# A change to a kernel

A Trainium2 kernel in Tile. Each change is traced through the code before it is run; then its result is given, and at the end why.

## The inputs

From the reference program:

~~~python
D_MODEL = 1024
BATCH = 1
SEQ = 1024
DEPTH = 1
CHUNK = 64
EPS = 1e-6
D_MIX = D_MODEL
CONV_K = 4
SSD_HEADS = 8
SSD_HEAD_DIM = 64
SSD_DIM = SSD_HEADS * SSD_HEAD_DIM
SSD_GROUPS = 2
SSD_STATE = 128
SSD_CONV_DIM = SSD_DIM + 2 * SSD_GROUPS * SSD_STATE
ATT_HEADS = 4
ATT_KV_HEADS = 2
ATT_HEAD_DIM = 64
ATT_DIM = ATT_HEADS * ATT_HEAD_DIM
ATT_KV_DIM = ATT_KV_HEADS * ATT_HEAD_DIM
WINDOW = 128
WIN_CHUNKS = WINDOW // CHUNK
GDN_HEADS = 4
GDN_HEAD_K = 64
GDN_HEAD_V = 64
GDN_KDIM = GDN_HEADS * GDN_HEAD_K
GDN_DIM = GDN_HEADS * GDN_HEAD_V
GDN_CONV_DIM = 2 * GDN_KDIM + GDN_DIM
FF = ((8 * D_MODEL // 3 + 255) // 256) * 256
IN_SIZES = (ATT_DIM, ATT_KV_DIM, ATT_KV_DIM,
            SSD_DIM, SSD_CONV_DIM, SSD_HEADS,
            GDN_CONV_DIM, GDN_DIM, GDN_HEADS, GDN_HEADS)
IN_COLS = sum(IN_SIZES)
kernel_name = "hybrid_ssd_swa_gdn_sandwich_block"
_drawn_inputs = setup_inputs
def setup_inputs(seed: int = 0) -> dict:
    key = jax.random.key(seed)
    ks = jax.random.split(key, 24)
    L = DEPTH
    def nrm(k, shape, scale):
        return jax.random.normal(k, shape, jnp.float32) * scale
    def gain(k, shape):
        return 1.0 + 0.05 * jax.random.normal(k, shape, jnp.float32)
    def dt_bias_init(k, shape):
        u = jax.random.uniform(k, shape, jnp.float32, math.log(1e-3), math.log(1e-1))
        dtv = jnp.exp(u)
        return dtv + jnp.log(-jnp.expm1(-dtv))
    def a_log_init(k, shape):
        return jnp.log(jax.random.uniform(k, shape, jnp.float32, 1.0, 16.0))
    return {
        "x": nrm(ks[0], (BATCH, SEQ, D_MODEL), 1.0),
        "pre_mix_norm": gain(ks[1], (L, D_MODEL)),
        "post_mix_norm": gain(ks[2], (L, D_MODEL)),
        "pre_ffn_norm": gain(ks[3], (L, D_MODEL)),
        "post_ffn_norm": gain(ks[4], (L, D_MODEL)),
        "w_in": nrm(ks[5], (L, D_MODEL, IN_COLS), D_MODEL ** -0.5),
        "w_out": nrm(ks[6], (L, D_MIX, D_MODEL), D_MIX ** -0.5),
        "attn_sinks": nrm(ks[7], (L, ATT_HEADS), 0.5),
        "ssd_conv_w": nrm(ks[8], (L, CONV_K, SSD_CONV_DIM), CONV_K ** -0.5),
        "ssd_conv_b": nrm(ks[9], (L, SSD_CONV_DIM), 0.01),
        "ssd_dt_bias": dt_bias_init(ks[10], (L, SSD_HEADS)),
        "ssd_A_log": a_log_init(ks[11], (L, SSD_HEADS)),
        "ssd_D": 1.0 + 0.1 * jax.random.normal(ks[12], (L, SSD_HEADS), jnp.float32),
        "ssd_norm_w": gain(ks[13], (L, SSD_DIM)),
        "gdn_conv_w": nrm(ks[14], (L, CONV_K, GDN_CONV_DIM), CONV_K ** -0.5),
        "gdn_dt_bias": dt_bias_init(ks[15], (L, GDN_HEADS)),
        "gdn_A_log": a_log_init(ks[16], (L, GDN_HEADS)),
        "gdn_norm_w": gain(ks[17], (L, GDN_HEAD_V)),
        "ffn_w_gate": nrm(ks[18], (L, D_MODEL, FF), D_MODEL ** -0.5),
        "ffn_w_up": nrm(ks[19], (L, D_MODEL, FF), D_MODEL ** -0.5),
        "ffn_w_down": nrm(ks[20], (L, FF, D_MODEL), FF ** -0.5),
    }
def setup_inputs(seed=0):
    import zlib
    import numpy as np
    out = dict(_drawn_inputs(seed))
    spreads = {}
    factors = {'attn_sinks': 64.0,
     'ssd_conv_b': 5.464,
     'gdn_dt_bias': 34.68,
     'gdn_norm_w': 3.663,
     'gdn_A_log': 8.0}
    for name, (base, spread) in spreads.items():
        noise = np.random.default_rng([zlib.crc32(name.encode()), seed]).standard_normal(out[name].shape)
        drawn = base * np.exp(spread * noise) if base else spread * noise
        out[name] = __import__('jax').numpy.asarray(drawn.astype(out[name].dtype))
    for name, factor in factors.items():
        out[name] = (out[name] * factor).astype(out[name].dtype)
    return out
~~~

## The kernel

This version passes the check below. Parts that the changes do not touch are left out, as marked.

~~~python
import math
from contextlib import ExitStack
import numpy as np
import concourse.bass as bass
import concourse.tile as tile
from concourse import mybir
F32 = mybir.dt.float32
F32R = mybir.dt.float32r
AF = mybir.ActivationFunctionType
ALU = mybir.AluOpType
PSUM = bass.MemoryType.PSUM
DRAM = bass.MemoryType.DRAM
AX = mybir.AxisListType.X
P = 128
SEQ = 1024
D = 1024
KB = D // P
HT = 512
NT = HT // P
FF = 2816
NF = FF // P
EPS = 1e-6
NEG = -1e30
CHUNKS = (5, 5, 4, 4, 4)
GT = 4
ACTS = 20
KQS = 3
SUBS = 2
SB = 2
EARLY = 2
CG = P // (GT * 16)
CW = 32 // CG
O_AQ, O_AK, O_AV, O_Z, O_X, O_DT, O_G, O_GZ, O_GB, O_GA = (
    0, 256, 384, 512, 1024, 2048, 2056, 2824, 3080, 3084)
INS = ["x", "pre_mix_norm", "post_mix_norm", "pre_ffn_norm", "post_ffn_norm", "w_in", "w_out",
# ... lines 36 to 38 left out
def shape_constants():
    i = np.arange(P)
    ident = np.eye(P, dtype=np.float32)
    upper = (i[:, None] <= i[None, :]).astype(np.float32)
    mask = np.where(i[:, None] <= i[None, :], 0.0, NEG).astype(np.float32)
    ones = np.ones((P, P), np.float32)
    sel = np.zeros((P, 12), np.float32)
    for h in range(12):
        sel[h, h] = sel[12 + h, h] = 1.0
    key = np.arange(2 * P) - P
    dist = np.abs(i[:, None] - key[None, :]).astype(np.float32)
    qc = i[:, None] // 64
    kc = key[None, :] // 64
    ok = (kc <= qc) & (kc >= qc - 2)
    tab = np.where(ok, -dist, NEG)
    return np.concatenate([ident, upper, ones, tab, mask, sel], axis=1).astype(np.float32)
def trunk(ctx, tc, a):
    nc = tc.nc
    dma = nc.sync.dma_start
    act = nc.scalar.activation
    vec, pool, pe = nc.vector, nc.gpsimd, nc.tensor
    stt = vec.scalar_tensor_tensor
    def f32(ap):
        return ap.bitcast(F32)
    perm = ctx.enter_context(tc.tile_pool(name="perm", bufs=1))
    wpool = ctx.enter_context(tc.tile_pool(name="wpool", bufs=3))
    hpool = ctx.enter_context(tc.tile_pool(name="hpool", bufs=1))
    npool = ctx.enter_context(tc.tile_pool(name="npool", bufs=4))
    small = ctx.enter_context(tc.tile_pool(name="small", bufs=3))
    dpool = ctx.enter_context(tc.tile_pool(name="dpool", bufs=1, space=DRAM))
    ps_mm = ctx.enter_context(tc.tile_pool(name="ps_mm", bufs=2, space=PSUM))
    ph1 = ExitStack()
    ps_gd = ph1.enter_context(tc.tile_pool(name="ps_gd", bufs=2, space=PSUM))
    ps_sd = ph1.enter_context(tc.tile_pool(name="ps_sd", bufs=2, space=PSUM))
    ps_at = ph1.enter_context(tc.tile_pool(name="ps_at", bufs=2, space=PSUM))
    banks = {"mm": ps_mm, "gd": ps_gd, "sd": ps_sd, "at": ps_at}
    jpool = [None, None]
    phase, cnt = [1], [0]
    def mx(name, stream="mm"):
        return banks[stream].tile([P, 512], F32, tag=stream, name=name)
    cst = perm.tile([P, 640], F32, name="cst")
    dma(cst[:, 0:128], a["consts"][:, 0:128])
    ident, upper, ones, neg_dist = cst[:, 0:128], cst[:, 128:256], cst[:, 256:384], cst[:, 384:640]
    mhalf = perm.tile([P, 8], F32, name="mhalf")
    pool.memset(mhalf, -0.5)
    ident_r = perm.tile([P, P], F32R, name="ident_r")
    mask_r = perm.tile([P, P], F32R, name="mask_r")
    sel_r = perm.tile([24, 12], F32R, name="sel_r")
    ncol = perm.tile([P, 24], F32, name="ncol")
    wconv = perm.tile([P, 14, 5], F32, name="wconv")
    row12 = perm.tile([P, 2, 12], F32, name="row12")
    dskip = perm.tile([P, 8], F32, name="dskip")
    sinks = perm.tile([P, 4], F32, name="sinks")
    arow = perm.tile([P, 12], F32, name="arow")
    def load_columns():
        nw = cpool.tile([P, HT + 3], F32, tag="cb", name="nw_in")
        pool.memset(nw[0:24, 0:P], 1.0)
        dma(nw[0:8, 0:P], a["pre_mix_norm"][0].rearrange("(k p) -> k p", p=P))
        dma(nw[8:16, 0:P], a["pre_ffn_norm"][0].rearrange("(k p) -> k p", p=P))
        dma(nw[18:22, 0:P], a["ssd_norm_w"][0].rearrange("(k p) -> k p", p=P))
        for i in range(4):
            dma(nw[22 + i // 2:23 + i // 2, (i % 2) * 64:(i % 2 + 1) * 64], a["gdn_norm_w"])
        pt = mx("pt_ncol", "gd")
        pe.transpose(pt[:, 0:24], nw[0:24, 0:P], ident[0:24, 0:24])
        vec.tensor_copy(ncol[:, 0:22], pt[:, 0:22])
        vec.tensor_scalar(ncol[:, 22:24], pt[:, 22:24], 0.5, None, op0=ALU.mult)
    def load_rest():
        dma(cst[:, 128:], a["consts"][:, 128:640])
        tmp = cpool.tile([P, HT + 3], F32, tag="cb", name="ctmp")
        dma(tmp[:, 0:140], a["consts"][:, 640:780])
        act(out=ident_r, in_=ident, func=AF.Copy)
        act(out=mask_r, in_=tmp[:, 0:128], func=AF.Copy)
        act(out=sel_r, in_=tmp[0:24, 128:140], func=AF.Copy)
        dma(row12[:, 0, 0:8], a["ssd_dt_bias"].to_broadcast([P, 8]))
        dma(row12[:, 0, 8:12], a["gdn_dt_bias"].to_broadcast([P, 4]))
        dma(row12[:, 1, 0:8], a["ssd_A_log"].to_broadcast([P, 8]))
        dma(row12[:, 1, 8:12], a["gdn_A_log"].to_broadcast([P, 4]))
        dma(dskip, a["ssd_D"].to_broadcast([P, 8]))
        dma(sinks, a["attn_sinks"].to_broadcast([P, 4]))
        act(out=arow, in_=row12[:, 1, :], func=AF.Exp)
        pt = mx("pt_conv", "gd")
        for nm, b0, c0 in (("gdn", 8, 0), ("gdn", 11, 384), ("ssd", 0, 0), ("ssd", 4, 512)):
            n = 3 if nm == "gdn" else 4
            cw = cpool.tile([P, HT + 3], F32, tag="cb", name=f"cw_{nm}{c0}")
            if nm == "gdn":
                pool.memset(cw[0:5, 0:n * P], 0.0)
            dma(cw[0:4, 0:n * P], a[f"{nm}_conv_w"][0][:, c0:c0 + n * P])
            if nm == "ssd":
                dma(cw[4:5, 0:n * P], a["ssd_conv_b"][:, c0:c0 + n * P])
            for b in range(n):
                c = 5 * (b0 + b)
                pe.transpose(pt[:, c:c + 5], cw[0:5, b * P:(b + 1) * P], ident[0:5, 0:5])
        act(out=wconv.rearrange("p b k -> p (b k)"), in_=pt[:, 0:70], func=AF.Copy, scale=0.5)
    def bc(ap, n):
        return ap[:, :, None].to_broadcast([ap.shape[0], ap.shape[1], n])
    def rsq(v, n, stream="mm"):
        r = small.tile([P, 8], F32, tag=f"rsq_{stream}", name="rsq")
        pool.tensor_tensor(r[:, 0:n], v, mhalf[:, 0:n], op=ALU.pow)
        return r[:, 0:n]
    def piece(name, parts, kb, zero_to=None):
        out = []
        with tc.high_priority():
            for k0 in range(0, kb, 4):
                n = min(4, kb - k0)
                raw = wpool.tile([P, 4, P], F32, tag="wr", name=f"wr_{name}{k0}")
                if zero_to is not None:
                    pool.memset(raw[:, :, zero_to:], 0.0)
                for lo, src in parts:
                    dma(raw[:, 0:n, lo:lo + src.shape[1]],
                        src[k0 * P:(k0 + n) * P].rearrange("(k p) c -> p k c", p=P))
                hi = wpool.tile([P, 4, P], F32R, tag="wh", name=f"wh_{name}{k0}")
                lo_ = wpool.tile([P, 4, P], F32R, tag="wl", name=f"wl_{name}{k0}")
                act(out=hi[:, 0:n], in_=raw[:, 0:n], func=AF.Copy)
                cnt[0] += 1
                eng = pool if phase[0] == 1 and cnt[0] % 2 else vec
                eng.tensor_tensor(lo_[:, 0:n], raw[:, 0:n], f32(hi[:, 0:n]), op=ALU.subtract)
                out += [(hi[:, k], lo_[:, k]) for k in range(n)]
        return out
    def gemm(ps, wp, hl):
        for k, ((whi, wlo), (hi, lo)) in enumerate(zip(wp, hl)):
            pe.matmul(ps, whi, hi, start=k == 0, stop=False)
            pe.matmul(ps, whi, lo, start=False, stop=False)
            pe.matmul(ps, wlo, hi, start=False, stop=k == len(wp) - 1)
    def split_alloc(name, hp):
        return [(hp.tile([P, HT], F32R, tag="hhi", name=f"hhi_{name}{k}", bufs=KB),
                 hp.tile([P, HT], F32R, tag="hlo", name=f"hlo_{name}{k}", bufs=KB))
                for k in range(KB)]
    def split_T(name, nats, t0, out, wcols, streams=("mm",)):
        n = len(nats)
        s = slice(t0 * P, (t0 + n) * P)
        for i, k0 in enumerate(range(0, KB, NT // n)):
            p = mx(f"tp_{name}{t0}{k0}", streams[i % len(streams)])
            for e in range(NT // n):
                for j in range(n):
                    c = (n * e + j) * P
                    pe.transpose(p[:, c:c + P], nats[j][:, (k0 + e) * P:(k0 + e + 1) * P], ident)
            for e in range(NT // n):
                k = k0 + e
                w = ncol[:, wcols + k:wcols + k + 1]
                q = p[:, n * e * P:n * (e + 1) * P]
                act(out=out[k][0][:, s], in_=q, func=AF.Copy, scale=w)
                stt(out=out[k][1][:, s], in0=q, scalar=w, in1=f32(out[k][0][:, s]),
                    op0=ALU.mult, op1=ALU.subtract)
    def rms_scale(t_nat):
        ss = small.tile([P, 2], F32, tag="ss", name="ss")
        for g in range(2):
            junk = jpool[0].tile([P, 512], mybir.dt.bfloat16, tag=jpool[1], name="junk", bufs=1)
            act(out=junk, in_=t_nat[:, g * 512:(g + 1) * 512], func=AF.Square,
                accum_out=ss[:, g:g + 1])
        return mean_rsq(ss, "mm")
    def mean_rsq(ss, name):
        v = small.tile([P, 1], F32, tag="ssv", name="ssv")
        vec.tensor_tensor(v, ss[:, 0:1], ss[:, 1:2], op=ALU.add)
        vec.tensor_scalar(v, v, 1.0 / D, EPS, op0=ALU.mult, op1=ALU.add)
        return rsq(v, 1)
    w_in = a["w_in"][0]
    x_in = a["x"][0]
    mixd = [dpool.tile([P, D], F32, name=f"mixd{t}") for t in range(2 * NT)]
    x1d = [dpool.tile([P, D], F32, name=f"x1d{t}") for t in range(2 * NT)]
    apool = ph1.enter_context(tc.tile_pool(name="apool", bufs=ACTS))
    kqpool = ph1.enter_context(tc.tile_pool(name="kqpool", bufs=KQS))
    hsm = ph1.enter_context(tc.tile_pool(name="hsm", bufs=2))
    cpool = ph1.enter_context(tc.tile_pool(name="cpool", bufs=2))
    mpool = ph1.enter_context(tc.tile_pool(name="mpool", bufs=1))
    stp = ph1.enter_context(tc.tile_pool(name="stp", bufs=1))
    jpool[:] = [cpool, "junk"]
    carry = stp.tile([P, 14, 3], F32, name="carry")
    S_bd = stp.tile([P, 2, P], F32, name="S_bd")
    pool.memset(S_bd, 0.0)
    ssd_st = stp.tile([P, 8, 64], F32, name="ssd_st")
    def load_norm(h):
        hT = None
        xts = []
        with tc.high_priority():
            for t in range(NT):
                xt = npool.tile([P, D], F32, tag="nat", name=f"x_{h}{t}")
                r0 = h * HT + t * P
                dma(xt, x_in[r0:r0 + P])
                xts.append(xt)
        step = 2 if h == 0 else NT
        for t0 in range(0, NT, step):
            nats = []
            for xt in xts[t0:t0 + step]:
                r = rms_scale(xt)
                vec.tensor_scalar(xt, xt, r, None, op0=ALU.mult)
                nats.append(xt)
            if t0 == 0:
                if h == 0:
                    load_columns()
                hT = split_alloc(f"a{h}", hpool)
            split_T(f"a{h}", nats, t0, hT, 0, ("gd", "sd", "at", "mm") if h == 0 else ("mm",))
        return hT
    def proj(h, hT, name, parts, zero_to=None):
        wp = piece(f"{name}{h}", parts, KB, zero_to)
        ps = ps_mm.tile([P, HT], F32, tag="mm", name=f"mm_{name}{h}")
        gemm(ps, wp, hT)
        return ps
    def conv_block(h, hT, name, col, b, out):
        ps = proj(h, hT, name, [(0, w_in[:, col:col + P])])
        cb = cpool.tile([P, HT + 3], F32, tag="cb", name=f"cb_{name}{h}")
        if h == 0:
            pool.memset(cb[:, 0:3], 0.0)
        else:
            pool.tensor_copy(cb[:, 0:3], carry[:, b, :])
        act(out=cb[:, 3:], in_=ps, func=AF.Copy)
        if h == 0:
            pool.tensor_copy(carry[:, b, :], cb[:, HT:HT + 3])
        u = out
        act(out=u, in_=ps, func=AF.Identity, scale=wconv[:, b, 3:4], bias=wconv[:, b, 4:5])
# ... lines 248 to 252 left out
        stt(out=out, in0=th, scalar=1.0, in1=u, op0=ALU.add, op1=ALU.mult)
    def gate_block(h, hT, name, col, out):
        ps = proj(h, hT, name, [(0, w_in[:, col:col + P])])
        th = cpool.tile([P, HT + 3], F32, tag="cb", name=f"gth_{name}{h}")[:, 0:HT]
        act(out=th, in_=ps, func=AF.Tanh, scale=0.5)
        stt(out=out, in0=th, scalar=1.0, in1=ps, op0=ALU.add, op1=ALU.mult)
    def ablk(name):
        return apool.tile([P, HT], F32, tag="act", name=name)
    def decay_block(h, hT):
        ps = proj(h, hT, "dt", [(0, w_in[:, O_DT:O_DT + 8]), (8, w_in[:, O_GA:O_GA + 4]),
                                (12, w_in[:, O_GB:O_GB + 4])], zero_to=16)
        dT = cpool.tile([P, HT + 3], F32, tag="cb", name=f"dT{h}")[0:16, 0:HT]
# ... lines 265 to 269 left out
        def sm(name, c=12, dt=F32):
            return hsm.tile([P, NT, c], dt, tag=name, name=f"{name}{h}")
        def tmp(name):
            return hsm.tile([P, NT, 12], F32, tag=name, name=f"{name}{h}", bufs=1)
# ... lines 274 to 277 left out
        vec.tensor_scalar(beta, beta, 1.0, 0.5, op0=ALU.add, op1=ALU.mult)
        ay = tmp("ay")
        stt(out=ay, in0=y, scalar=-1.0, in1=y, op0=ALU.mult, op1=ALU.max)
# ... lines 281 to 283 left out
        vec.tensor_scalar(d, e, 2.0, None, op0=ALU.add)
        vec.reciprocal(d, d)
        s = tmp("s")
        vec.tensor_tensor(s, e, d, op=ALU.mult)
        z = tmp("z")
        vec.tensor_tensor(z, s, s, op=ALU.mult)
# ... lines 290 to 293 left out
        stt(out=q, in0=q, scalar=1.0, in1=s, op0=ALU.add, op1=ALU.mult)
        vec.tensor_scalar(y, y, 0.0, None, op0=ALU.max)
        sp = sm("sp")
        stt(out=sp, in0=q, scalar=2.0, in1=y, op0=ALU.mult, op1=ALU.add)
        da = tmp("da")
        stt(out=da, in0=sp, scalar=-1.0, in1=arow[:, None, :].to_broadcast([P, NT, 12]),
            op0=ALU.mult, op1=ALU.mult)
# ... lines 301 to 306 left out
        cs = tmp("cs")
# ... lines 308 to 312 left out
        vec.tensor_tensor(dec, tot3, cs, op=ALU.subtract)
# ... lines 314 to 316 left out
        chl = hsm.tile([P, NT, 24], F32R, tag="chl", name=f"chl{h}", bufs=1)
# ... lines 318 to 322 left out
        csT = hsm.tile([24, HT], F32R, tag="csT", name=f"csT{h}")
# ... lines 324 to 338 left out
    def gdn_pre(h, t, sc, kq):
        n = f"{h}{t}"
        E = mpool.tile([P, 4, P], F32, tag="gE", name=f"gE{n}")
        decay_mats(sc, t, 8, 4, E, f"g{n}")
        tsl = slice(t * P, (t + 1) * P)
# ... lines 344 to 348 left out
        kn = mpool.tile([P, 256], F32, tag="kn", name=f"kn{n}", bufs=GT)
        act(out=kn, in_=pk[:, 0:256], func=AF.Copy)
        sq = mpool.tile([P, HT], F32, tag="sq", name=f"sq{n}").rearrange("p (a b) -> p a b", a=8)
        act(out=sq.rearrange("p a b -> p (a b)"), in_=pk, func=AF.Square)
        def s4(tag, c=4):
            return mpool.tile([P, c], F32, tag=tag, name=f"{tag}{n}", bufs=GT + 1)
        ssq = s4("ssq", 8)
        vec.tensor_reduce(ssq, sq, axis=AX, op=ALU.add)
        vec.tensor_scalar(ssq, ssq, EPS, None, op0=ALU.add)
# ... lines 358 to 365 left out
        Wn = mpool.tile([P, 4, P], F32, tag="Wn", name=f"Wn{n}", bufs=GT)
        QK = mpool.tile([P, 4, P], F32, tag="QK", name=f"QK{n}", bufs=GT)
# ... lines 368 to 372 left out
        for e in range(2):
            for b in range(2):
                hh = 2 * b + e
                stt(out=Wn[:, hh, :], in0=g4[e][:, b, 0], scalar=nbR2[:, hh:hh + 1],
                    in1=E[:, hh, :], op0=ALU.mult, op1=ALU.mult)
            vec.tensor_tensor(QK[:, e::2, :], g4[e][:, :, 1], E[:, e::2, :], op=ALU.mult)
        return dict(n=n, kn=kn, rq=rq, rinv=rinv, bR2=bR2, bR2d=bR2d, Wn=Wn, QK=QK, kq=kq,
                    tsl=tsl, t=t, h=h, sc=sc)
    def gdn_diag(grp, name):
        cd = dpool.tile([GT, 4, 4, 32, 32], F32, tag="cd", name=f"cd{name}", bufs=2)
        for i, g in enumerate(grp):
            for b in range(4):
                s = slice(b * 32, (b + 1) * 32)
                dma(cd[i, :, b].rearrange("h j i -> j h i"), g["Wn"][s, :, s])
        W = mpool.tile([P, D], F32, tag="Wst", name=f"Wst{name}").rearrange("p (j i) -> p j i", j=32)
        src = cd.rearrange("t h b j i -> (t h b) (j i)")
        for c in range(CG):
            dma(W[c::CG].rearrange("p j i -> p (j i)"), src)
        pool.memset(W.rearrange("p j i -> p (j i)")[:, 0:1024:33], 1.0)
        T = mpool.tile([P, CW, 32], F32, tag="Tst", name=f"Tst{name}")
        dma(T, a["tinit"].rearrange("p (c j) -> p c j", c=CW))
        pr = mpool.tile([P, HT], F32, tag="sq", name=f"Tpr{name}").rearrange("p (c j) -> p c j", c=CW)
        cuts = [slice(c, c + CW // SUBS) for c in range(0, CW, CW // SUBS)]
        for i in range(1, 32):
            for c in cuts:
                vec.tensor_tensor(pr[:, c, 0:i + 1], T[:, c, 0:i + 1],
                                  W[:, None, 0:i + 1, i].to_broadcast([P, CW // SUBS, i + 1]),
                                  op=ALU.mult)
            for c in cuts:
                vec.tensor_reduce(T[:, c, i], pr[:, c, 0:i + 1], axis=AX, op=ALU.add)
        vd = dpool.tile([GT, 4, P, 32], F32, tag="vd", name=f"vd{name}", bufs=2)
        dma(vd.rearrange("t h (q c) j -> (t h q) (c j)", c=CW), T.rearrange("p c j -> p (c j)"))
        return vd
    def gdn_inv(g, vd, i):
        n = g["n"]
        Wn = g["Wn"]
        Vd = mpool.tile([P, 4, 32], F32, tag="Vd", name=f"Vd{n}")
        dma(Vd, vd[i].rearrange("h p j -> p h j"))
        V = mpool.tile([P, 4, P], F32, tag="V", name=f"V{n}")
        pool.memset(V, 0.0)
        T64 = mpool.tile([64, 4, 64], F32, tag="T64", name=f"T64{n}")
        pool.memset(T64, 0.0)
        T2 = mpool.tile([P, 4, 32], F32, tag="T2", name=f"T2{n}")
        for b in range(4):
            s = slice(b * 32, (b + 1) * 32)
            pool.tensor_copy(V[s, :, s], Vd[s])
        vec.transpose(T2, Vd)
        pool.tensor_copy(T64[0:32, :, 0:32], T2[0:32])
        pool.tensor_copy(T64[32:64, :, 32:64], T2[32:64])
        p1 = mx(f"lx{n}", "gd")
        x1 = p1[:, 0:128].rearrange("p (h c) -> p h c", h=4)
        X = mpool.tile([P, 4, 32], F32, tag="X32", name=f"X32{n}")
        for A in (0, 64):
            B = A + 32
# ... lines 427 to 432 left out
        for A in (0, 64):
            B = A + 32
# ... lines 435 to 444 left out
        X6 = mpool.tile([P, 4, 64], F32, tag="X64", name=f"X64{n}")
# ... lines 446 to 451 left out
    def gdn_scan(g, vT, gzT):
        n, t, tsl, sc, kq = g["n"], g["t"], g["tsl"], g["sc"], g["kq"]
        first = g["h"] == 0 and t == 0
        egc = bc(sc["ecs"][:, t, 8:12], 64)
        def t256(tag):
            return mpool.tile([P, 4, 64], F32, tag=tag, name=f"{tag}{n}")
# ... lines 458 to 507 left out
        s4 = small.tile([P, 4], F32, tag="gs4", name=f"gs4{n}")
        vec.tensor_reduce(s4, sq, axis=AX, op=ALU.add)
        rq2 = small.tile([P, 4], F32, tag="grq2", name=f"grq2{n}")
        pool.tensor_tensor(rq2, g["rq"], g["rq"], op=ALU.mult)
        vec.tensor_tensor(s4, s4, rq2, op=ALU.mult)
        vec.tensor_scalar(s4, s4, 1.0 / 64.0, EPS, op0=ALU.mult, op1=ALU.add)
        r = rsq(s4, 4, "gd")
        cm = small.tile([P, 4], F32, tag="gcm", name=f"gcm{n}")
        pool.tensor_tensor(cm, r, g["rq"], op=ALU.mult)
        vec.tensor_tensor(oo, oo, bc(cm, 64), op=ALU.mult)
        pool.tensor_tensor(oo, oo, gz, op=ALU.mult)
        dma(mixd[g["h"] * NT + t][:, 768:1024], oo.rearrange("p h d -> p (h d)"))
    def ssd_tile(h, t, g, sc, xT, BT, CT, zT):
        n = f"{h}{t}{g}"
        first, last = h == 0 and t == 0, h == 1 and t == NT - 1
        tsl = slice(t * P, (t + 1) * P)
        hs = slice(4 * g, 4 * g + 4)
        def s256(tag, bufs=SB):
            return mpool.tile([P, 4, 64], F32, tag=tag, name=f"{tag}{n}", bufs=bufs)
        def v4(ap):
            return ap.rearrange("p (h d) -> p h d", h=4)
        E = mpool.tile([P, 4, P], F32, tag="sE", name=f"sE{n}", bufs=2)
# ... lines 530 to 537 left out
        bn = mpool.tile([P, P], F32, tag="bn", name=f"bn{n}", bufs=SB)
# ... lines 539 to 568 left out
        vec.tensor_tensor(y, yd, xd, op=ALU.add)
        vec.tensor_tensor(y, y, zn, op=ALU.mult)
        ss = small.tile([P, 1], F32, tag="sss", name=f"sss{n}")
# ... lines 572 to 574 left out
        vec.tensor_scalar(y, y, r, None, op0=ALU.mult)
        dma(mixd[h * NT + t][:, 256 + g * 256:512 + g * 256], y.rearrange("p h d -> p (h d)"))
    def att_tile(h, t, kv, aq, ak, av, prev):
        n = f"{h}{t}{kv}"
        first = h == 0 and t == 0
        tsl = slice(t * P, (t + 1) * P)
        k0 = P if first else 0
        rows = slice(kv * 64, (kv + 1) * 64)
        hs = slice(2 * kv, 2 * kv + 2)
        def s2(tag):
            return small.tile([P, 2], F32, tag=tag, name=f"{tag}{n}", bufs=2)
        sc_ = mpool.tile([P, 2, 2 * P], F32, tag="asc", name=f"asc{n}", bufs=2)
# ... lines 587 to 600 left out
        m, nm, es, sm = s2("am"), s2("anm"), s2("aes"), s2("asm")
        vec.tensor_reduce(m, sc_[:, :, k0:], axis=AX, op=ALU.max)
        stt(out=m, in0=m, scalar=0.125, in1=sinks[:, hs], op0=ALU.mult, op1=ALU.max)
# ... lines 604 to 609 left out
        vec.tensor_tensor(sm, sm, es, op=ALU.add)
        vec.reciprocal(sm, sm)
        pT = mpool.tile([P, 2, 2, P], F32, tag="apT", name=f"apT{n}")
        kts = [1] if first else [0, 1]
        pp = mx(f"tp_p{n}", "at").rearrange("p (k e l) -> p k e l", k=2, e=2)
# ... lines 615 to 629 left out
        o = mpool.tile([P, 2, 64], F32, tag="aout", name=f"aout{n}", bufs=1)
# ... lines 631 to 634 left out
    def half(h, hT, before_att):
        sc = decay_block(h, hT)
        kq = [kqpool.tile([P, 2, HT], F32, tag="kq", name=f"kq{h}{b}") for b in range(2)]
        for b in range(2):
            conv_block(h, hT, f"gk{b}", O_G + 256 + b * P, 10 + b, kq[b][:, 0])
            conv_block(h, hT, f"gq{b}", O_G + b * P, 8 + b, kq[b][:, 1])
        vT, gzT = [], []
        grp = [gdn_pre(h, t, sc, kq) for t in range(NT)]
        vd = gdn_diag(grp, f"{h}")
        for b in range(2):
            vT.append(ablk(f"gv{h}{b}"))
            conv_block(h, hT, f"gv{b}", O_G + 512 + b * P, 12 + b, vT[b])
        for b in range(2):
            gzT.append(ablk(f"gz{h}{b}"))
            gate_block(h, hT, f"gz{b}", O_GZ + b * P, gzT[b])
        for t in range(NT):
            gdn_inv(grp[t], vd, t)
            gdn_scan(grp[t], vT, gzT)
        for g in range(2):
            blk = {}
            for nm, b in (("B", 4 + g), ("C", 6 + g), ("x0", 2 * g), ("x1", 2 * g + 1)):
                blk[nm] = ablk(f"{nm}{h}{g}")
                conv_block(h, hT, f"{nm}{g}", O_X + b * P, b, blk[nm])
            for b in range(2):
                blk[f"z{b}"] = ablk(f"z{b}{h}{g}")
                gate_block(h, hT, f"z{b}{g}", O_Z + (2 * g + b) * P, blk[f"z{b}"])
            for t in range(NT):
                ssd_tile(h, t, g, sc, (blk["x0"], blk["x1"]), blk["B"], blk["C"],
                         (blk["z0"], blk["z1"]))
        aq = []
        for b in range(2):
            ps = proj(h, hT, f"aq{b}", [(0, w_in[:, b * 64:b * 64 + 64]),
                                        (64, w_in[:, 128 + b * 64:192 + b * 64])])
            aq.append(ablk(f"aq{h}{b}"))
            act(out=aq[b], in_=ps, func=AF.Copy)
        ps = proj(h, hT, "ak", [(0, cols(O_AK))])
        ak = ablk(f"ak{h}")
        act(out=ak, in_=ps, func=AF.Copy)
        ps = proj(h, hT, "av", [(0, cols(O_AV))])
        avT = cpool.tile([P, HT + 3], F32, tag="cb", name=f"avT{h}")[:, 0:HT]
        act(out=avT, in_=ps, func=AF.Copy)
        p = mx(f"tp_av{h}")
        for t in range(NT):
            pe.transpose(p[:, t * P:(t + 1) * P], avT[:, t * P:(t + 1) * P], ident)
        av = ablk(f"av{h}").rearrange("p (t c) -> p t c", t=NT)
        act(out=av, in_=p.rearrange("p (t c) -> p t c", t=NT), func=AF.Copy)
        nxt = before_att()
        for t in range(NT):
            for kv in range(2):
                att_tile(h, t, kv, aq, ak, av, att_prev[0])
        att_prev[0] = (ak, av)
        return nxt
    def post(name, h, t, outT, wrow, res_src, sink, tpool, tag, streams):
        tsl = slice(t * P, (t + 1) * P)
        r0 = h * NT + t
        pp, ss2 = [], small.tile([P, 2], F32, tag="ss2", name=f"ss2{name}{t}")
        for g in range(2):
            p = mx(f"tp_o{name}{t}{g}", streams[(2 * t + g) % len(streams)])
            for c in range(4):
                pe.transpose(p[:, c * P:(c + 1) * P], outT[4 * g + c][:, tsl], ident)
            junk = jpool[0].tile([P, 512], mybir.dt.bfloat16, tag=jpool[1], name="junko", bufs=1)
            act(out=junk, in_=p, func=AF.Square, accum_out=ss2[:, g:g + 1])
            pp.append(p)
        r = mean_rsq(ss2, name)
        xt = npool.tile([P, D], F32, tag="nat", name=f"res{name}{t}")
        dma(xt, res_src(r0))
        for g in range(2):
            s = slice(g * 512, (g + 1) * 512)
            tm = tpool.tile([P, 512], F32, tag=tag, name=f"otm{name}{t}{g}", bufs=2)
            stt(out=tm, in0=pp[g], scalar=r, in1=wrow[g], op0=ALU.mult, op1=ALU.mult)
            vec.tensor_tensor(xt[:, s], xt[:, s], tm, op=ALU.add)
        dma(sink(r0), xt)
        return xt
    def out_proj(h, mpool_, opool, tag, obufs, streams):
        mT = split_alloc(f"m{h}", mpool_)
        nats = []
        for t in range(NT):
            mt = npool.tile([P, D], F32, tag="nat", name=f"mixn{h}{t}")
            dma(mt, mixd[h * NT + t])
            nats.append(mt)
        split_T(f"m{h}", nats, 0, mT, 16, streams)
        outT = []
        for b in range(8):
            wp = piece(f"wo{h}{b}", [(0, a["w_out"][0][:, b * P:(b + 1) * P])], KB)
            ps = ps_mm.tile([P, HT], F32, tag="mm", name=f"mm_o{h}{b}")
            gemm(ps, wp, mT)
            o = opool.tile([P, HT], F32, tag=tag, name=f"oT{h}{b}", bufs=obufs)
            act(out=o, in_=ps, func=AF.Copy)
            outT.append(o)
        row = []
        for g in range(2):
            r = opool.tile([P, HT], F32, tag=tag, name=f"pm_row{h}{g}", bufs=obufs)
            dma(r, a["post_mix_norm"][:, g * HT:(g + 1) * HT].to_broadcast([P, HT]))
            row.append(r)
        return outT, row
    def ffn_in(h, x1_tile, hp, streams):
        hT = split_alloc(f"f{h}", hp)
        x1 = []
        for t in range(NT):
            xt = x1_tile(t)
            r = rms_scale(xt)
            vec.tensor_scalar(xt, xt, r, None, op0=ALU.mult)
            x1.append(xt)
        split_T(f"f{h}", x1, 0, hT, 8, streams)
        return hT
    def x_rows(r):
        return x_in[r * P:(r + 1) * P]
    hT = load_norm(0)
    load_rest()
    hT = half(0, hT, lambda: load_norm(1))
    half(1, hT, lambda: None)
    outT0, row0 = out_proj(0, hpool, apool, "act", ACTS, ("mm",))
    h2 = [ffn_in(0, lambda t: post("o0", 0, t, outT0, row0, x_rows, lambda r: x1d[r], cpool, "cb",
                                   ("sd",)), hpool, ("mm",))]
    ph1.close()
    phase[0] = 2
    ph2 = ctx.enter_context(tc.tile_pool(name="ph2", bufs=1, reuse_waits="tile"))
    banks["tp"] = ctx.enter_context(tc.tile_pool(name="ps_tp", bufs=2, space=PSUM, reuse_waits="tile"))
    banks["f"] = ctx.enter_context(tc.tile_pool(name="ps_f", bufs=4, space=PSUM, reuse_waits="tile"))
    jpool[:] = [ph2, "junk"]
    wg, wu, wd = a["ffn_w_gate"][0], a["ffn_w_up"][0], a["ffn_w_down"][0]
    def gate_up(f, hs):
        c = slice(f * P, (f + 1) * P)
        n = f"{f}_{hs[0]}"
        gp = piece(f"g{n}", [(0, wg[:, c])], KB)
        up = piece(f"u{n}", [(0, wu[:, c])], KB)
        for h in hs:
            pg = mx(f"fg{f}{h}", "f")
            gemm(pg, gp, h2[h])
            pu = mx(f"fu{f}{h}", "f")
            gemm(pu, up, h2[h])
            sg = ph2.tile([P, HT], F32, tag="sg", name=f"sg{f}{h}", bufs=2)
            act(out=sg, in_=pg, func=AF.Silu)
            vec.tensor_tensor(sg, sg, pu, op=ALU.mult)
            hi = ph2.tile([P, HT], F32R, tag="fhi", name=f"fhi{f}{h}", bufs=2 * max(CHUNKS))
            lo = ph2.tile([P, HT], F32R, tag="flo", name=f"flo{f}{h}", bufs=2 * max(CHUNKS))
            act(out=hi, in_=sg, func=AF.Copy)
            vec.tensor_tensor(lo, sg, f32(hi), op=ALU.subtract)
            fT[h].append((hi, lo))
    def down(ci, f0, nf, b, hs):
        dp = piece(f"d{ci}{b}_{hs[0]}", [(0, wd[f0 * P:(f0 + nf) * P, b * P:(b + 1) * P])], nf)
        for h in hs:
            ps = mx(f"mm_d{ci}{b}{h}")
            gemm(ps, dp, fT[h])
            if ci == 0:
                act(out=acc[h][b], in_=ps, func=AF.Copy)
            else:
                vec.tensor_tensor(acc[h][b], acc[h][b], ps, op=ALU.add)
    fT = [[], []]
    for f in range(0, EARLY):
        gate_up(f, (0,))
    outT1, row1 = out_proj(1, ph2, ph2, "oT", 10, ("tp",))
    h2.append(ffn_in(1, lambda t: post("o1", 1, t, outT1, row1, x_rows, lambda r: x1d[r], ph2, "otm",
                                       ("tp",)), ph2, ("tp",)))
    pf_row = []
    for g in range(2):
        r = ph2.tile([P, HT], F32, tag=f"pf{g}", name=f"pf_row{g}")
        dma(r, a["post_ffn_norm"][:, g * HT:(g + 1) * HT].to_broadcast([P, HT]))
        pf_row.append(r)
    acc = [[ph2.tile([P, HT], F32, tag=f"acc{h}{b}" if h == 0 else "oT", name=f"acc{h}{b}",
                     bufs=1 if h == 0 else 10) for b in range(8)] for h in range(2)]
    for f in range(EARLY, CHUNKS[0]):
        gate_up(f, (0,))
    for f in range(CHUNKS[0]):
        gate_up(f, (1,))
    f0 = 0
    for ci, nf in enumerate(CHUNKS):
        if ci > 0:
            fT = [[], []]
            for f in range(f0, f0 + nf):
                gate_up(f, (0, 1))
        last = ci == len(CHUNKS) - 1
        for hs in ((0,), (1,)) if last else ((0, 1),):
            for b in range(8):
                down(ci, f0, nf, b, hs)
        f0 += nf
    out = a["out"][0]
    for h in range(2):
        for t in range(NT):
            post(f"f{h}", h, t, acc[h], pf_row, lambda r: x1d[r],
                 lambda r: out[r * P:(r + 1) * P], ph2, "otm", ("tp", "tp", "f", "f"))
def kernel(**inputs):
    import concourse.bacc as bacc
    from concourse.bass_utils import run_bass_kernel_spmd
    nc = bacc.Bacc("TRN2", target_bir_lowering=False, num_devices=1)
    arrays, args = {}, {}
    def add(name, arr):
        arr = np.ascontiguousarray(arr)
        arrays[f"in_{name}_dram"] = arr
        args[name] = nc.dram_tensor(f"in_{name}_dram", arr.shape, mybir.dt.from_np(arr.dtype),
                                    kind="ExternalInput").ap()
    for name in INS:
        add(name, inputs[name])
    add("consts", shape_constants())
    tinit = np.zeros((P, CW, 32), np.float32)
    for p in range(P):
        for c in range(CW):
            tinit[p, c, (p % CG) * CW + c] = 1.0
    add("tinit", tinit.reshape(P, CW * 32))
    args["out"] = nc.dram_tensor("out_0_dram", (1, SEQ, D), F32, kind="ExternalOutput").ap()
    with tile.TileContext(nc, schedule_with_timeline_sim=True) as tc:
        with ExitStack() as ctx:
            trunk(ctx, tc, args)
    r = run_bass_kernel_spmd(nc, [arrays], core_ids=[0])
    return r.results[0]["out_0_dram"]
~~~

## The check

Each version is built for the chip and then run in the instruction-level simulator with its race detector on. The run must end, and the outputs must be finite and agree with the reference within bounds. A version can fail by a data race, a semaphore race, a deadlock, NaN or inf, wrong values, a read of memory that it has not written, or a refusal by the build. The simulator fills memory that was never written with NaN and refuses most reads of bytes that still belong to an earlier tile. Tile gives a tile its slot at its first write; tiles of one tag take their slots in the order in which the code first writes them, while other ready work may be reordered; a deadlock over slots is found when the kernel is built. The race detector takes semaphore waits and drains, with what follows from them, as order. Queue order serves between TensorE's matmuls and transposes, except in the row-tile case below; on another engine it does not order a compute instruction's write after an earlier compute instruction's read, whatever the distance. It also counts as data races, when nothing orders them, two engines on one PSUM bank and 32-partition quadrant, reads included; two matmuls from different row tiles of one tiling mode into one bank and quadrant; and two Pool instructions in which different Q7 cores both read or both write the same 16 partitions, the cores being counted from each operand's start partition. A wait on an engine's compute instruction covers its earlier compute instructions. Most reads of SBUF or PSUM bytes last written under another tensor's name are refused, padding included.

## Change 1, to the kernel above

~~~diff
--- before.py
+++ after.py
@@ -21,13 +21,13 @@
 NF = FF // P
 EPS = 1e-6
 NEG = -1e30
-CHUNKS = (5, 5, 4, 4, 4)
+CHUNKS = (4, 4, 4, 3, 3, 4)
 GT = 4
 ACTS = 20
 KQS = 3
-SUBS = 2
 SB = 2
 EARLY = 2
+WS = 9
 CG = P // (GT * 16)
 CW = 32 // CG
 O_AQ, O_AK, O_AV, O_Z, O_X, O_DT, O_G, O_GZ, O_GB, O_GA = (
@@ -62,6 +62,7 @@
         return ap.bitcast(F32)
     perm = ctx.enter_context(tc.tile_pool(name="perm", bufs=1))
     wpool = ctx.enter_context(tc.tile_pool(name="wpool", bufs=3))
+    wsp = [None]
     hpool = ctx.enter_context(tc.tile_pool(name="hpool", bufs=1))
     npool = ctx.enter_context(tc.tile_pool(name="npool", bufs=4))
     small = ctx.enter_context(tc.tile_pool(name="small", bufs=3))
@@ -146,14 +147,26 @@
                 for lo, src in parts:
                     dma(raw[:, 0:n, lo:lo + src.shape[1]],
                         src[k0 * P:(k0 + n) * P].rearrange("(k p) c -> p k c", p=P))
-                hi = wpool.tile([P, 4, P], F32R, tag="wh", name=f"wh_{name}{k0}")
-                lo_ = wpool.tile([P, 4, P], F32R, tag="wl", name=f"wl_{name}{k0}")
+                hi = wsp[0].tile([P, 4, P], F32R, tag="wh", name=f"wh_{name}{k0}")
+                lo_ = wsp[0].tile([P, 4, P], F32R, tag="wl", name=f"wl_{name}{k0}")
                 act(out=hi[:, 0:n], in_=raw[:, 0:n], func=AF.Copy)
                 cnt[0] += 1
                 eng = pool if phase[0] == 1 and cnt[0] % 2 else vec
                 eng.tensor_tensor(lo_[:, 0:n], raw[:, 0:n], f32(hi[:, 0:n]), op=ALU.subtract)
                 out += [(hi[:, k], lo_[:, k]) for k in range(n)]
         return out
+    def row_piece(name, src, hi, lo):
+        with tc.high_priority():
+            raw = wpool.tile([P, 4, P], F32, tag="wr", name=f"wr_{name}").rearrange("p a b -> p (a b)")
+            dma(raw, src)
+            act(out=hi, in_=raw, func=AF.Copy)
+            vec.tensor_tensor(lo, raw, f32(hi), op=ALU.subtract)
+        return hi, lo
+    def gemm_rows(ps, hl, wp, tsl):
+        for k, ((hi, lo), (whi, wlo)) in enumerate(zip(hl, wp)):
+            pe.matmul(ps, hi[:, tsl], whi, start=k == 0, stop=False)
+            pe.matmul(ps, hi[:, tsl], wlo, start=False, stop=False)
+            pe.matmul(ps, lo[:, tsl], whi, start=False, stop=k == len(wp) - 1)
     def gemm(ps, wp, hl):
         for k, ((whi, wlo), (hi, lo)) in enumerate(zip(wp, hl)):
             pe.matmul(ps, whi, hi, start=k == 0, stop=False)
@@ -171,7 +184,7 @@
             for e in range(NT // n):
                 for j in range(n):
                     c = (n * e + j) * P
-                    pe.transpose(p[:, c:c + P], nats[j][:, (k0 + e) * P:(k0 + e + 1) * P], ident)
+                    pe.transpose(p[:, c:c + P], nats[j](k0 + e), ident)
             for e in range(NT // n):
                 k = k0 + e
                 w = ncol[:, wcols + k:wcols + k + 1]
@@ -179,6 +192,10 @@
                 act(out=out[k][0][:, s], in_=q, func=AF.Copy, scale=w)
                 stt(out=out[k][1][:, s], in0=q, scalar=w, in1=f32(out[k][0][:, s]),
                     op0=ALU.mult, op1=ALU.subtract)
+    def cols_of(xt):
+        return lambda k: xt[:, k * P:(k + 1) * P]
+    def halves_of(o):
+        return lambda k: o[k // 4][:, k % 4 * P:(k % 4 + 1) * P]
     def rms_scale(t_nat):
         ss = small.tile([P, 2], F32, tag="ss", name="ss")
         for g in range(2):
@@ -195,6 +212,7 @@
     x_in = a["x"][0]
     mixd = [dpool.tile([P, D], F32, name=f"mixd{t}") for t in range(2 * NT)]
     x1d = [dpool.tile([P, D], F32, name=f"x1d{t}") for t in range(2 * NT)]
+    wsp[0] = ph1.enter_context(tc.tile_pool(name="wsp1", bufs=3))
     apool = ph1.enter_context(tc.tile_pool(name="apool", bufs=ACTS))
     kqpool = ph1.enter_context(tc.tile_pool(name="kqpool", bufs=KQS))
     hsm = ph1.enter_context(tc.tile_pool(name="hsm", bufs=2))
@@ -221,7 +239,7 @@
             for xt in xts[t0:t0 + step]:
                 r = rms_scale(xt)
                 vec.tensor_scalar(xt, xt, r, None, op0=ALU.mult)
-                nats.append(xt)
+                nats.append(cols_of(xt))
             if t0 == 0:
                 if h == 0:
                     load_columns()
@@ -392,14 +410,10 @@
         T = mpool.tile([P, CW, 32], F32, tag="Tst", name=f"Tst{name}")
         dma(T, a["tinit"].rearrange("p (c j) -> p c j", c=CW))
         pr = mpool.tile([P, HT], F32, tag="sq", name=f"Tpr{name}").rearrange("p (c j) -> p c j", c=CW)
-        cuts = [slice(c, c + CW // SUBS) for c in range(0, CW, CW // SUBS)]
         for i in range(1, 32):
-            for c in cuts:
-                vec.tensor_tensor(pr[:, c, 0:i + 1], T[:, c, 0:i + 1],
-                                  W[:, None, 0:i + 1, i].to_broadcast([P, CW // SUBS, i + 1]),
-                                  op=ALU.mult)
-            for c in cuts:
-                vec.tensor_reduce(T[:, c, i], pr[:, c, 0:i + 1], axis=AX, op=ALU.add)
+            vec.tensor_tensor(pr[:, :, 0:i + 1], T[:, :, 0:i + 1],
+                              W[:, None, 0:i + 1, i].to_broadcast([P, CW, i + 1]), op=ALU.mult)
+            vec.tensor_reduce(T[:, :, i], pr[:, :, 0:i + 1], axis=AX, op=ALU.add)
         vd = dpool.tile([GT, 4, P, 32], F32, tag="vd", name=f"vd{name}", bufs=2)
         dma(vd.rearrange("t h (q c) j -> (t h q) (c j)", c=CW), T.rearrange("p c j -> p (c j)"))
         return vd
@@ -684,74 +698,67 @@
                 att_tile(h, t, kv, aq, ak, av, att_prev[0])
         att_prev[0] = (ak, av)
         return nxt
-    def post(name, h, t, outT, wrow, res_src, sink, tpool, tag, streams):
-        tsl = slice(t * P, (t + 1) * P)
-        r0 = h * NT + t
-        pp, ss2 = [], small.tile([P, 2], F32, tag="ss2", name=f"ss2{name}{t}")
+    def block(name, h, mT, hT, wtile, otile, rows, pair, tstream):
+        step = 2 if pair else NT
+        for t0 in range(0, NT, step):
+            nats = []
+            for t in range(t0, t0 + step):
+                mt = npool.tile([P, D], F32, tag="nat", name=f"mixn{h}{t}")
+                dma(mt, mixd[h * NT + t])
+                nats.append(cols_of(mt))
+            split_T(f"m{h}", nats, t0, mT, 16, (tstream,))
+        o = [[None, None] for _ in range(NT)]
+        ss = [small.tile([P, 2], F32, tag="oss", name=f"oss{h}{t}", bufs=NT) for t in range(NT)]
         for g in range(2):
-            p = mx(f"tp_o{name}{t}{g}", streams[(2 * t + g) % len(streams)])
-            for c in range(4):
-                pe.transpose(p[:, c * P:(c + 1) * P], outT[4 * g + c][:, tsl], ident)
-            junk = jpool[0].tile([P, 512], mybir.dt.bfloat16, tag=jpool[1], name="junko", bufs=1)
-            act(out=junk, in_=p, func=AF.Square, accum_out=ss2[:, g:g + 1])
-            pp.append(p)
-        r = mean_rsq(ss2, name)
-        xt = npool.tile([P, D], F32, tag="nat", name=f"res{name}{t}")
-        dma(xt, res_src(r0))
+            cs = slice(g * HT, (g + 1) * HT)
+            wp = [row_piece(f"wo{h}{g}{k}", a["w_out"][0][k * P:(k + 1) * P, cs],
+                            wtile(f"woh{h}{g}{k}"), wtile(f"wol{h}{g}{k}")) for k in range(KB)]
+            for t in range(NT):
+                r0 = h * NT + t
+                if g == 1:
+                    xt = npool.tile([P, D], F32, tag="nat", name=f"res{h}{t}")
+                    dma(xt, x_in[r0 * P:(r0 + 1) * P])
+                ps = ps_mm.tile([P, HT], F32, tag="mm", name=f"mm_o{h}{g}{t}")
+                gemm_rows(ps, mT, wp, slice(t * P, (t + 1) * P))
+                o[t][g] = otile(f"o{h}{g}{t}", t, g)
+                act(out=o[t][g], in_=ps, func=AF.Copy)
+                junk = jpool[0].tile([P, 512], mybir.dt.bfloat16, tag=jpool[1], name="junko", bufs=1)
+                act(out=junk, in_=ps, func=AF.Square, accum_out=ss[t][:, g:g + 1])
+                if g == 0:
+                    continue
+                r = mean_rsq(ss[t], name)
+                for e in range(2):
+                    s = slice(e * 512, (e + 1) * 512)
+                    stt(out=o[t][e], in0=o[t][e], scalar=r, in1=rows[e], op0=ALU.mult, op1=ALU.mult)
+                    vec.tensor_tensor(xt[:, s], xt[:, s], o[t][e], op=ALU.add)
+                dma(x1d[r0], xt)
+                r = rms_scale(xt)
+                for e in range(2):
+                    vec.tensor_scalar(o[t][e], xt[:, e * 512:(e + 1) * 512], r, None, op0=ALU.mult)
+                if t % 2:
+                    split_T(f"f{h}", [halves_of(o[t - 1]), halves_of(o[t])], t - 1, hT, 8, (tstream,))
+        return hT
+    def norm_rows(src, tiles):
         for g in range(2):
-            s = slice(g * 512, (g + 1) * 512)
-            tm = tpool.tile([P, 512], F32, tag=tag, name=f"otm{name}{t}{g}", bufs=2)
-            stt(out=tm, in0=pp[g], scalar=r, in1=wrow[g], op0=ALU.mult, op1=ALU.mult)
-            vec.tensor_tensor(xt[:, s], xt[:, s], tm, op=ALU.add)
-        dma(sink(r0), xt)
-        return xt
-    def out_proj(h, mpool_, opool, tag, obufs, streams):
-        mT = split_alloc(f"m{h}", mpool_)
-        nats = []
-        for t in range(NT):
-            mt = npool.tile([P, D], F32, tag="nat", name=f"mixn{h}{t}")
-            dma(mt, mixd[h * NT + t])
-            nats.append(mt)
-        split_T(f"m{h}", nats, 0, mT, 16, streams)
-        outT = []
-        for b in range(8):
-            wp = piece(f"wo{h}{b}", [(0, a["w_out"][0][:, b * P:(b + 1) * P])], KB)
-            ps = ps_mm.tile([P, HT], F32, tag="mm", name=f"mm_o{h}{b}")
-            gemm(ps, wp, mT)
-            o = opool.tile([P, HT], F32, tag=tag, name=f"oT{h}{b}", bufs=obufs)
-            act(out=o, in_=ps, func=AF.Copy)
-            outT.append(o)
-        row = []
-        for g in range(2):
-            r = opool.tile([P, HT], F32, tag=tag, name=f"pm_row{h}{g}", bufs=obufs)
-            dma(r, a["post_mix_norm"][:, g * HT:(g + 1) * HT].to_broadcast([P, HT]))
-            row.append(r)
-        return outT, row
-    def ffn_in(h, x1_tile, hp, streams):
-        hT = split_alloc(f"f{h}", hp)
-        x1 = []
-        for t in range(NT):
-            xt = x1_tile(t)
-            r = rms_scale(xt)
-            vec.tensor_scalar(xt, xt, r, None, op0=ALU.mult)
-            x1.append(xt)
-        split_T(f"f{h}", x1, 0, hT, 8, streams)
-        return hT
-    def x_rows(r):
-        return x_in[r * P:(r + 1) * P]
+            dma(tiles[g], src[:, g * HT:(g + 1) * HT].to_broadcast([P, HT]))
+        return tiles
     hT = load_norm(0)
     load_rest()
     hT = half(0, hT, lambda: load_norm(1))
     half(1, hT, lambda: None)
-    outT0, row0 = out_proj(0, hpool, apool, "act", ACTS, ("mm",))
-    h2 = [ffn_in(0, lambda t: post("o0", 0, t, outT0, row0, x_rows, lambda r: x1d[r], cpool, "cb",
-                                   ("sd",)), hpool, ("mm",))]
+    rows = norm_rows(a["post_mix_norm"], [cpool.tile([P, HT + 3], F32, tag="cb", name=f"pm_row0{g}")[:, 0:HT]
+                                          for g in range(2)])
+    mT = split_alloc("m0", hpool)
+    h2 = [block("o0", 0, mT, mT, lambda nm: apool.tile([P, HT], F32R, tag="act", name=nm),
+                lambda nm, t, g: ablk(nm), rows, False, "mm")]
     ph1.close()
     phase[0] = 2
     ph2 = ctx.enter_context(tc.tile_pool(name="ph2", bufs=1, reuse_waits="tile"))
     banks["tp"] = ctx.enter_context(tc.tile_pool(name="ps_tp", bufs=2, space=PSUM, reuse_waits="tile"))
     banks["f"] = ctx.enter_context(tc.tile_pool(name="ps_f", bufs=4, space=PSUM, reuse_waits="tile"))
     jpool[:] = [ph2, "junk"]
+    wsp[0] = ctx.enter_context(tc.tile_pool(name="wsp2", bufs=WS, reuse_waits="tile"))
+    ftile = lambda nm, tag, dt=F32R: ph2.tile([P, HT], dt, tag=tag, name=nm, bufs=2 * max(CHUNKS))
     wg, wu, wd = a["ffn_w_gate"][0], a["ffn_w_up"][0], a["ffn_w_down"][0]
     def gate_up(f, hs):
         c = slice(f * P, (f + 1) * P)
@@ -766,33 +773,55 @@
             sg = ph2.tile([P, HT], F32, tag="sg", name=f"sg{f}{h}", bufs=2)
             act(out=sg, in_=pg, func=AF.Silu)
             vec.tensor_tensor(sg, sg, pu, op=ALU.mult)
-            hi = ph2.tile([P, HT], F32R, tag="fhi", name=f"fhi{f}{h}", bufs=2 * max(CHUNKS))
-            lo = ph2.tile([P, HT], F32R, tag="flo", name=f"flo{f}{h}", bufs=2 * max(CHUNKS))
+            hi, lo = ftile(f"fhi{f}{h}", "fhi"), ftile(f"flo{f}{h}", "flo")
             act(out=hi, in_=sg, func=AF.Copy)
             vec.tensor_tensor(lo, sg, f32(hi), op=ALU.subtract)
             fT[h].append((hi, lo))
-    def down(ci, f0, nf, b, hs):
-        dp = piece(f"d{ci}{b}_{hs[0]}", [(0, wd[f0 * P:(f0 + nf) * P, b * P:(b + 1) * P])], nf)
-        for h in hs:
-            ps = mx(f"mm_d{ci}{b}{h}")
-            gemm(ps, dp, fT[h])
+    def down(ci, f0, nf, order):
+        wp = {}
+        for g, t in order:
+            if g not in wp:
+                cs = slice(g * HT, (g + 1) * HT)
+                wp[g] = [row_piece(f"d{ci}{g}{f}", wd[f * P:(f + 1) * P, cs],
+                                   *[wsp[0].tile([P, 4, P], F32R, tag=tg, name=f"{tg}_d{ci}{g}{f}")
+                                     .rearrange("p a b -> p (a b)") for tg in ("wh", "wl")])
+                         for f in range(f0, f0 + nf)]
+            h, j = t // NT, t % NT
+            ps = mx(f"mm_d{ci}{g}{t}", "f")
+            gemm_rows(ps, fT[h], wp[g], slice(j * P, (j + 1) * P))
             if ci == 0:
-                act(out=acc[h][b], in_=ps, func=AF.Copy)
+                act(out=acc[t][g], in_=ps, func=AF.Copy)
             else:
-                vec.tensor_tensor(acc[h][b], acc[h][b], ps, op=ALU.add)
+                vec.tensor_tensor(acc[t][g], acc[t][g], ps, op=ALU.add)
+            if ci == len(CHUNKS) - 1 and g == 1:
+                finish(t)
+    out = a["out"][0]
+    def finish(t):
+        xt = npool.tile([P, D], F32, tag="nat", name=f"resf{t}")
+        dma(xt, x1d[t])
+        ss = small.tile([P, 2], F32, tag="oss", name=f"fss{t}", bufs=NT)
+        for g in range(2):
+            junk = jpool[0].tile([P, 512], mybir.dt.bfloat16, tag=jpool[1], name="junkf", bufs=1)
+            act(out=junk, in_=acc[t][g], func=AF.Square, accum_out=ss[:, g:g + 1])
+        r = mean_rsq(ss, f"f{t}")
+        for g in range(2):
+            s = slice(g * 512, (g + 1) * 512)
+            stt(out=acc[t][g], in0=acc[t][g], scalar=r, in1=pf_row[g], op0=ALU.mult, op1=ALU.mult)
+            eng = vec if g == 0 or t == 2 * NT - 1 else pool
+            eng.tensor_tensor(xt[:, s], xt[:, s], acc[t][g], op=ALU.add)
+        dma(out[t * P:(t + 1) * P], xt)
     fT = [[], []]
     for f in range(0, EARLY):
         gate_up(f, (0,))
-    outT1, row1 = out_proj(1, ph2, ph2, "oT", 10, ("tp",))
-    h2.append(ffn_in(1, lambda t: post("o1", 1, t, outT1, row1, x_rows, lambda r: x1d[r], ph2, "otm",
-                                       ("tp",)), ph2, ("tp",)))
-    pf_row = []
-    for g in range(2):
-        r = ph2.tile([P, HT], F32, tag=f"pf{g}", name=f"pf_row{g}")
-        dma(r, a["post_ffn_norm"][:, g * HT:(g + 1) * HT].to_broadcast([P, HT]))
-        pf_row.append(r)
-    acc = [[ph2.tile([P, HT], F32, tag=f"acc{h}{b}" if h == 0 else "oT", name=f"acc{h}{b}",
-                     bufs=1 if h == 0 else 10) for b in range(8)] for h in range(2)]
+    rows = norm_rows(a["post_mix_norm"], [ph2.tile([P, HT], F32, tag=f"pf{g}", name=f"pm_row1{g}")
+                                          for g in range(2)])
+    mT = split_alloc("m1", ph2)
+    h2.append(block("o1", 1, mT, mT, lambda nm: ph2.tile([P, HT], F32R, tag="acc", name=nm, bufs=16),
+                    lambda nm, t, g: ftile(nm, ("fhi", "flo")[g], F32), rows, True, "tp"))
+    pf_row = norm_rows(a["post_ffn_norm"], [ph2.tile([P, HT], F32, tag=f"pf{g}", name=f"pf_row{g}")
+                                            for g in range(2)])
+    acc = [[ph2.tile([P, HT], F32, tag="acc", name=f"acc{t}{g}", bufs=16) for g in range(2)]
+           for t in range(2 * NT)]
     for f in range(EARLY, CHUNKS[0]):
         gate_up(f, (0,))
     for f in range(CHUNKS[0]):
@@ -803,16 +832,12 @@
             fT = [[], []]
             for f in range(f0, f0 + nf):
                 gate_up(f, (0, 1))
-        last = ci == len(CHUNKS) - 1
-        for hs in ((0,), (1,)) if last else ((0, 1),):
-            for b in range(8):
-                down(ci, f0, nf, b, hs)
+        if ci == len(CHUNKS) - 1:
+            order = [(g, t) for t in range(2 * NT) for g in range(2)]
+        else:
+            order = [(g, t) for g in range(2) for t in range(2 * NT)]
+        down(ci, f0, nf, order)
         f0 += nf
-    out = a["out"][0]
-    for h in range(2):
-        for t in range(NT):
-            post(f"f{h}", h, t, acc[h], pf_row, lambda r: x1d[r],
-                 lambda r: out[r * P:(r + 1) * P], ph2, "otm", ("tp", "tp", "f", "f"))
 def kernel(**inputs):
     import concourse.bacc as bacc
     from concourse.bass_utils import run_bass_kernel_spmd
~~~

### Trace

1. Hunks in order.
- Constants: `CHUNKS` becomes (4,4,4,3,3,4), `SUBS` goes, `WS = 9` arrives; `ACTS = 20` stays.
- `piece`: `wh`/`wl` move from `wpool` to `wsp[0]`.
- New `row_piece` (raw from tag `wr`, hi/lo supplied by the caller) and `gemm_rows` (activations stationary, weight rows moving, N = 512).
- `split_T`: `nats[j]` becomes a function; `cols_of` and `halves_of` are added.
- `wsp1` pool, bufs 3, opened in `ph1`.
- `gdn_diag`: the two column cuts merge.
- `post`, `out_proj`, `ffn_in` are replaced by `block` and `norm_rows`. The half 0 call uses `apool` tag `act` for both weights and outputs.
- Phase 2: `wsp2`, `ftile`, a new `down`, `finish`, and `acc` with 16 bufs.
- The tail loop of `post` calls goes, replaced by `finish`.

2. Chunks. 4+4+4+3+3+4 = 22 = NF. `fhi`/`flo` have 2*4 = 8 slots. A chunk of 4 over two halves writes 8 of each, so it fits.

3. `gdn_diag`. GT = 4 gives CG = 128/64 = 2 and CW = 16. At i = 1 the product covers `pr[:, :, 0:2]` and the reduce writes `T[:, :, 1]`; at i = 31 it covers 32 columns, and `pr` is 16*32 = 512 wide. `W` broadcasts over 16. Each reduce result is read by the next multiply as a tracked dependency. The arithmetic equals the two cuts together.

4. `gemm_rows` orientation. A matmul computes lhsT.T @ rhs. `hi[:, tsl]` is [128 features, 128 tokens] and `whi` is [128 features, 512 outputs]. The result is [128 tokens, 512], one full bank of fp32. Only k = 0's first matmul has start, only the last has stop. The same three split products are formed as in `gemm`. Legal, with the right orientation.

5. Is `mT` overwritten while still needed, since `block("o0", 0, mT, mT, ...)` passes it twice? At g = 1, t = 1, `split_T(..., t - 1, hT, 8, ...)` writes columns 0:256. Both uses of those columns (g = 0 and g = 1 for t = 0, 1) come earlier in the code, and t = 2, 3 read only 256:512. At t = 3 columns 256:512 are written after their last use. The tracked write-after-read edges close it on values.

6. Slots of tag `act` in the half 0 call. Weights: `wtile` is `lambda nm: apool.tile([P, HT], F32R, tag="act", name=nm)`, called twice per k over KB = 8, so 16 tiles per g. Outputs: `otile` is `ablk(nm)`, also tag `act`, one per (g, t). Capacity is `bufs=ACTS` = 20. `rows` lies in `cpool`, so it takes none here.
- g = 0: 16 weight tiles are written, then `o[0][0]`..`o[3][0]`, one for each t. That makes 16 + 4 = 20, provided half 1's blocks have been released; their readers all precede this and do not depend on it.
- After the g = 0 matmuls of t = 3, the 16 weight tiles are released. The four g = 0 outputs are not: the only later reads are at g = 1, in `stt(out=o[t][e], in0=o[t][e], ...)` and onward through `halves_of`.
- g = 1: 16 new weight tiles take the 16 freed slots. Occupation is 4 + 16 = 20 again.
- g = 1, t = 0: `gemm_rows` reads all 8 pairs, then `act(out=o[t][g], in_=ps, func=AF.Copy)` first writes `o[0][1]`, the 21st simultaneous tile.

7. Can anything release a slot before that write? Question taken for each of the 20 holders.
- `o[0][0]`: its last reads are in the `split_T` at t = 1, behind `stt` with `r`. That `r` comes from `mean_rsq(ss[0])`, but the tile's later transposes also wait for `halves_of(o[0])` to exist in program order, after the write of `o[0][1]`. Even its normalised rewrite reads `xt` through `rms_scale(xt)`, which needs the `e = 1` half of `xt`, and that adds `o[0][1]`. So it waits on the blocked tile.
- `o[1][0]`, `o[2][0]`, `o[3][0]`: used at g = 1 for their own t, where `o[t][1]` is also needed. Those come later in the same tag order, after `o[0][1]`.
- The 16 g = 1 weights: each is read by the matmuls of t = 0, 1, 2 and 3. The last is t = 3.

8. Could TensorE run on to t = 3 while `o[0][1]` waits, and so release the weights? `ps` comes from `ps_mm`, tag `mm`, bufs 2. t = 0 takes one bank and t = 1 the other. The t = 0 bank is released only after its readers, and one of those readers is the Copy that writes `o[0][1]`. The t = 2 matmuls need that bank or t = 1's, and t = 1's is read by the Copy into `o[1][1]`, a tile that comes after `o[0][1]` in the tag order. So t = 2 cannot start, t = 3 cannot either, and no weight tile is released.

The cycle is: `o[0][1]` waits for a slot, slots wait for the t = 3 matmuls, those wait for a `mm` bank, and the bank waits for the write of `o[0][1]`. Reordering other ready work cannot shorten it, because the t = 0 result needs all 16 weights before its Copy can be issued. Demand would rise to 22 at t = 1.

9. The half 1 call for contrast. Weights use tag `acc` with 16 bufs, exactly 16 per g. Outputs use `fhi`/`flo` with 8 each: EARLY = 2 tiles plus 4 outputs is 6. Outputs and weights do not share a tag, so this call is not short.

10. Phase 2 weights. The last chunk holds both g at once: 2*4 = 8 `wh` tiles against WS = 9. The `gate_up` pieces hold 4. `acc` has 16 tiles in 16 slots, after the g = 1 weights are released. It fits.

11. Space, phase 2, KiB per partition: perm 4.2, `wr` 6, hpool 32, npool 16, small about 1.3, `sg` 4, `fhi`+`flo` 32, hhi/hlo 32, `acc` 32, `pf` 4, junk 1, `wsp2` 36. About 200.5 against the 208 the Trainium skill's SBUF page gives as usable. PSUM: 2+2+4 = 8 banks. In phase 1, `wh`/`wl` only change pool and `oss` is tiny.

12. `finish`: the Pool add touches only SBUF, and `acc[t][g]` is written by ci = 0 before any add. Each `x1d[t]` is written by one of the two blocks. No fault there.

13. Weighing. The values, banks and space close. Steps 6 to 8 give 21 live tiles for 20 slots of tag `act`, with a closed cycle on every schedule, which should be found while the kernel is built. The expected outcome is a deadlock over slots in the first `block` call.

Verdict before the run: it deadlocks (chance of passing: 4 in 100).

### Result

The version deadlocked.

~~~text
DeadlockException: Deadlock detected!
Tile mixn10_6447 (needed by I-6448, InstDMACopy from kernel.py::707) is waiting for a slot of tag 'nat' of pool 'npool' (bufs=4); all of that tag's slots are held by res00_5959, res01_6012, res02_6101, res03_6154.
Tile o010_5986 (needed by I-5987, InstActivation from kernel.py::724) is waiting for a slot of tag 'act' of pool 'apool' (bufs=20); all of that tag's slots are held by o000_5820, o001_5849, o002_5878, o003_5907, woh010_5911, woh011_5917, woh012_5923, woh013_5929, woh014_5935, woh015_5941, woh016_5947, woh017_5953, wol010_5912, wol011_5918, wol012_5924, wol013_5930, wol014_5936, wol015_5942, wol016_5948, wol017_5954.
Tile wr_wo103_6551 (needed by I-6552, InstDMACopy from kernel.py::161) is waiting for a slot of tag 'wr' of pool 'wpool' (bufs=3); all of that tag's slots are held by wr_wo100_6533, wr_wo101_6539, wr_wo102_6545.
If the tiles on a line above must be live at the same time, raise bufs= for their tag or give some of them another tag.
  line 860, in kernel: with tile.TileContext(nc, schedule_with_timeline_sim=True) as tc:
~~~

## Trying a fix

Steps 6 to 8 found this fault. The message's `o010` is their `o[0][1]`; the 20 holders of `act` are `o000` to `o003` plus sixteen `woh01`/`wol01` tiles. The `nat` and `wr` lines are later work queued behind it. The second-half outputs need slots elsewhere; idle `kq` has three.

~~~diff
--- before.py
+++ after.py
@@ -751,5 +751,6 @@
     mT = split_alloc("m0", hpool)
     h2 = [block("o0", 0, mT, mT, lambda nm: apool.tile([P, HT], F32R, tag="act", name=nm),
-                lambda nm, t, g: ablk(nm), rows, False, "mm")]
+                lambda nm, t, g: ablk(nm) if g == 0 else kqpool.tile([P, HT], F32, tag="kq", name=nm),
+                rows, False, "mm")]
     ph1.close()
     phase[0] = 2
~~~

Tag `act` now peaks at 16 weights plus 4 outputs, exactly 20. Four outputs share the three `kq` slots: `split_T` at t = 1 frees two before the fourth is needed, and its banks precede those of t = 2 and 3. The `kq` tiles of half 1 are done by then, `kqpool` is still open, and no space is added. The remaining risk is a second fault in phase 2, where the trace counts about 200.5 of 208 KiB. Chance of passing: 82 in 100.

The patched version passed the check.

The run confirms the count and the reuse of three `kq` slots by four outputs; no chip ran the patched version. The patch cures the fault and keeps the change. The fourth second-half output waits for a slot that the `split_T` at t = 1 frees, but its bank in tag `mm` already comes after the banks of that `split_T`. The reads of the half 1 `kq` tiles lie in left-out lines; the calls that receive those tiles all come before `block` in the code. The `nat` holders `res00` to `res03` cannot end before the second-half outputs of their own t are written, so that wait follows from the code. That the `wr` wait is queued behind the fault too is likely, and consistent with the pass.

## Why change 1 failed

The rule comes from the message: a tile that finds every slot of its tag held waits, and when no holder can end without that tile, the build reports a deadlock. Before the change, `out_proj` took its weights from `wpool`, and only eight `oT` tiles and two rows used tag `act`: 10 of 20 slots. No output there waited for a slot that a weight held.

On a chip. The build stops while the instructions are being ordered, so no program exists and nothing reaches a chip.

The trace in hindsight. The forecast was right, and steps 6 to 8 decided it. The `mm` bank link in step 8 rests on the code alone, since the message prints no wait for that tag; the step also leaves out the `split_T` banks of t = 1, which come before t = 2 in the same tag and only lengthen the wait. The trace did not foresee the `nat` and `wr` waits that accompany the fault. In step 7, program order alone makes no transpose of `o[0][0]` wait; the link through `rms_scale(xt)`, which the step also names, is what ties that tile to `o[0][1]`.

To carry over. When a rewrite puts more tiles under one tag, count the live tiles at each first write. Where every slot is held, check that at least one holder's last use does not depend on that write, directly or through the waits of other tags.
